# A change to a kernel

A Trainium2 kernel in raw Bass. Each change is traced through the code before it is run; then its result is given, and at the end why.

## The inputs

From the reference program:

~~~python
D_MODEL = 1024
BATCH = 1
SEQ = 2048
DEPTH = 1
DEC_BATCH = 8
DEC_SEQ = 1
PAST_LEN = 16384
PAGE_SIZE = 128
ML_HEADS = 4
ML_DK = D_MODEL // 8
ML_DV = D_MODEL // 8
ML_WIDTH = ML_HEADS * ML_DV
ML_QK_WIDTH = ML_HEADS * ML_DK
ML_CHUNK = 128
CM_HEADS = 4
CM_HEAD_DIM = D_MODEL // 8
CM_WIDTH = CM_HEADS * CM_HEAD_DIM
CM_CHUNK = 128
MIX_WIDTH = ML_WIDTH + CM_WIDTH
IN_SIZES = (ML_QK_WIDTH, ML_QK_WIDTH, ML_WIDTH, ML_WIDTH, ML_HEADS, ML_HEADS, CM_WIDTH, CM_WIDTH)
N_IN = sum(IN_SIZES)
D_FF = -(-8 * D_MODEL // (3 * 256)) * 256
N_MOD = 6
EPS = 1e-6
kernel_name = "hybrid_mlstm_chunkmlp_decode_step"
_drawn_inputs = setup_inputs
def setup_inputs(seed: int = 0) -> dict:
    key = jax.random.key(seed)
    ks = jax.random.split(key, 24)
    f = jnp.float32
    nrm = lambda k_, s: jax.random.normal(k_, s, f)
    inp = {}
    inp['x_prompt'] = nrm(ks[0], (BATCH, SEQ, D_MODEL))
    inp['x_sample'] = nrm(ks[1], (DEC_BATCH, DEC_SEQ, D_MODEL))
    inp['c_prompt'] = nrm(ks[2], (BATCH, D_MODEL))
    inp['c_sample'] = nrm(ks[3], (DEC_BATCH, D_MODEL))
    inp['state_mlstm_C'] = 0.5 * nrm(ks[4], (DEPTH, DEC_BATCH, ML_HEADS, ML_DV, ML_DK))
    inp['state_mlstm_n'] = 0.5 * nrm(ks[5], (DEPTH, DEC_BATCH, ML_HEADS, ML_DK))
    inp['state_mlstm_m'] = nrm(ks[6], (DEPTH, DEC_BATCH, ML_HEADS))
    inp['w_ada'] = nrm(ks[7], (DEPTH, D_MODEL, N_MOD * D_MODEL)) * D_MODEL ** -0.5
    inp['b_ada'] = 0.02 * nrm(ks[8], (DEPTH, N_MOD * D_MODEL))
    inp['g_norm1'] = 1.0 + 0.05 * nrm(ks[9], (DEPTH, D_MODEL))
    inp['w_in'] = nrm(ks[10], (DEPTH, D_MODEL, N_IN)) * D_MODEL ** -0.5
    f_bias = jnp.broadcast_to(jnp.linspace(3.0, 6.0, ML_HEADS, dtype=f), (DEPTH, ML_HEADS))
    i_bias = 0.1 * nrm(ks[11], (DEPTH, ML_HEADS))
    inp['b_gate'] = jnp.concatenate([i_bias, f_bias + 0.05 * nrm(ks[12], (DEPTH, ML_HEADS))], axis=-1)
    inp['g_mlstm_head'] = 1.0 + 0.05 * nrm(ks[13], (DEPTH, ML_HEADS, ML_DV))
    inp['ln_v_g'] = 1.0 + 0.05 * nrm(ks[14], (DEPTH, CM_HEADS, CM_HEAD_DIM))
    inp['ln_v_b'] = 0.02 * nrm(ks[15], (DEPTH, CM_HEADS, CM_HEAD_DIM))
    inp['w_s'] = nrm(ks[16], (DEPTH, CM_HEADS, CM_CHUNK, CM_CHUNK)) * CM_CHUNK ** -0.5
    inp['b_s'] = 1.0 + 0.1 * nrm(ks[17], (DEPTH, CM_HEADS, CM_CHUNK))
    inp['w_out'] = nrm(ks[18], (DEPTH, MIX_WIDTH, D_MODEL)) * MIX_WIDTH ** -0.5
    inp['g_norm2'] = 1.0 + 0.05 * nrm(ks[19], (DEPTH, D_MODEL))
    inp['w_gate_up'] = nrm(ks[20], (DEPTH, D_MODEL, 2 * D_FF)) * D_MODEL ** -0.5
    inp['w_down'] = nrm(ks[21], (DEPTH, D_FF, D_MODEL)) * D_FF ** -0.5
    inp['g_final'] = 1.0 + 0.05 * nrm(ks[22], (D_MODEL,))
    return inp
def setup_inputs(seed=0):
    import zlib
    import numpy as np
    out = dict(_drawn_inputs(seed))
    spreads = {}
    factors = {'g_mlstm_head': 4.37, 'ln_v_b': 2.856}
    for name, (base, spread) in spreads.items():
        noise = np.random.default_rng([zlib.crc32(name.encode()), seed]).standard_normal(out[name].shape)
        drawn = base * np.exp(spread * noise) if base else spread * noise
        out[name] = __import__('jax').numpy.asarray(drawn.astype(out[name].dtype))
    for name, factor in factors.items():
        out[name] = (out[name] * factor).astype(out[name].dtype)
    return out
~~~

## The kernel

This version passes the check below. Parts that the changes do not touch are left out, as marked.

~~~python
from contextlib import ExitStack
import concourse.bass as bass
from concourse import mybir
F32 = mybir.dt.float32
F32R = mybir.dt.float32r
BF16 = mybir.dt.bfloat16
ALU = mybir.AluOpType
ACT = mybir.ActivationFunctionType
AX = mybir.AxisListType
P = 128
D = 1024
KT = D // P
SEQ = 2048
BLK = 512
NBLK = SEQ // BLK
TT = BLK // P
H = 4
HW = H * P
NB = 8
R = NB + 1
NMOD = 6
DFF = 2816
FT = DFF // P
N_IN = 6 * HW + 2 * H
Q0, K0, V0, O0, GATE0 = 0, HW, 2 * HW, 3 * HW, 4 * HW
U0 = GATE0 + 2 * H
S0 = U0 + HW
# ... lines 28 to 34 stand in the diff
S_UP = S_OUT + N_OUT
S_DOWN = S_UP + 2 * FT
# ... lines 37 to 45 stand in the diff
UPW = DFF // 8
class Signal:
    def __init__(self, sem, per=0, before=0):
        self.sem, self.per, self.before = sem, per, before
    def at(self, blk, n):
        return blk * self.per + (self.before + n)
def hybrid_step(nc, x_prompt, x_sample, c_prompt, c_sample, state_C, state_n, state_m, w_ada, b_ada,
# ... lines 53 to 56 left out
    with ctx:
        base = 16512
        def place(name, shape, dt, at):
            return nc.alloc_sbuf_tensor_at(name, shape, dt, offset=base + at)
        top = [0]
        def new(name, shape, dt):
            n = 4 if dt != BF16 else 2
            for s in shape[1:]:
                n *= s
            at = top[0]
            top[0] += (n + 31) // 32 * 32
            return place(name, shape, dt, at), at
        hT_hi, HT = new("hT_hi", [P, KT, BLK], F32R)
        hT_lo, _ = new("hT_lo", [P, KT, BLK], F32R)
        act_hi, U = new("act_hi", [P, FT, BLK], F32R)
        act_lo, _ = new("act_lo", [P, FT, BLK], F32R)
        x_sb, X = new("x_sb", [P, TT, D], F32)
        x1, X1 = new("x1", [P, TT, D], F32)
        work, WK = new("work", [P, 4, BLK], F32)
        raw, _ = new("raw", [P, 2, KT, P], F32)
# ... lines 77 to 80 left out
        kT = place("kT", [P, H, BLK], F32, U + 8 * kb)
        vT = place("vT", [P, H, BLK], F32, U + 16 * kb)
        v_tm = place("v_tm", [P, TT, H, P], F32, U + 24 * kb)
        sigT = place("sigT", [P, H, BLK], F32, U + 32 * kb)
        uT = place("uT", [P, H, BLK], F32, U + 40 * kb)
# ... lines 86 to 92 stand in the diff
        E_sb = place("E_sb", [P, H, P], F32, X1)
# ... lines 94 to 98 left out
        R1 = place("R1", [P, BLK], F32, X1 + 12 * kb)
        CT, _ = new("CT", [P, H, P], F32)
        NT, _ = new("NT", [P, H], F32)
        mst, _ = new("mst", [P, TT + 1], F32)
        sel, _ = new("sel", [P, H, P], F32)
        last_row, _ = new("last_row", [P, P], F32)
        wT, _ = new("wT", [P, H, P], F32)
        bias_cm, _ = new("bias_cm", [P, H, P], F32)
        g_fin, _ = new("g_fin", [P, D], F32)
        mask, _ = new("mask", [P, P], BF16)
        identb, _ = new("identb", [P, P], BF16)
        ident, _ = new("ident", [P, P], F32)
        gw_hi, _ = new("gw_hi", [P, KT * 36 + 92], F32R)
        gw_lo, _ = new("gw_lo", [P, KT * 36 + 92], F32R)
        modT, _ = new("modT", [P, NMOD * KT], F32)
        prmT, _ = new("prmT", [P, NPR], F32)
        A1, _ = new("A1", [P, KT], F32)
        A2, _ = new("A2", [P, KT], F32)
        gb, _ = new("gb", [P, 1], F32)
        onecol, _ = new("onecol", [P, 1], F32)
# ... lines 119 to 125 stand in the diff
        dd, _ = new("dd", [P, 4, H], F32)
        SS, _ = new("SS", [P, TT, H], F32)
        SSm, _ = new("SSm", [P, TT, H], F32)
        rml, _ = new("rml", [P, TT, H], F32)
        bst, _ = new("bst", [P, H, 6], F32)
        MV, _ = new("MV", [P, TT, H, 2], F32)
        lnv, _ = new("lnv", [P, TT, H], F32)
        rln, _ = new("rln", [P, TT, H], F32)
# ... lines 134 to 164 left out
        bank = [ctx.enter_context(nc.psum_tensor(f"bank{i}", [P, 512], F32)) for i in range(8)]
# ... lines 166 to 171 stand in the diff
                sems[name] = ctx.enter_context(nc.semaphore(name))
            return sems[name]
        def signal(name, per, before=0):
            return Signal(sem(name), per, before)
# ... lines 176 to 178 left out
        slab_used = signal("slab_used", NSLAB, 1)
        evac = signal("evac", N_WIN + N_OUT + FT + KT, 1)
        gated = signal("gated", FT, 1)
        act_hi_done = signal("act_hi_done", FT)
        act_ready = signal("act_ready", FT)
# ... lines 184 to 196 stand in the diff
        gates_ps = signal("gates_ps", 1)
        row_n = signal("row_n", 1)
# ... lines 199 to 205 left out
        vtr = signal("vtr", TT)
        vtm_done = signal("vtm_done", TT)
        ktr = signal("ktr", TT)
        row_e = signal("row_e", 1)
        a_done = signal("a_done", TT)
        ktm_done = signal("ktm_done", TT)
# ... lines 212 to 215 left out
        num_done = signal("num_done", TT)
        den_read = signal("den_read", TT)
        ct_done = signal("ct_done", TT, 1)
        ssm_done = signal("ssm_done", 1)
        rml_done = signal("rml_done", 1)
        vstr = signal("vstr", TT)
        vstm_done = signal("vstm_done", TT)
# ... lines 223 to 233 stand in the diff
        ada_v = w_ada[0].rearrange("(k p) n -> p k n", p=P)
# ... lines 235 to 304 left out
        def _(pool):
# ... lines 306 to 338 left out
            power(sem("r2s"), sm["r"][:, :], sm["ms"][:, :], 1, NB)
            pool.wait_ge(sem("ms3s"), 1)
            power(sem("r3s"), sm["r"][:, :], sm["ms"][:, :], 1, NB)
# ... lines 342 to 344 left out
            pool.dma_start(x_sb[:, :, :], x_v[0]).then_inc(x_in.sem, 16)
            def root(blk, n):
# ... lines 347 to 353 stand in the diff
                    else:
# ... lines 355 to 361 left out
                              lnv[:, :, :].rearrange("p c h -> p (c h)"), TT * H, P)
# ... lines 363 to 373 stand in the diff
                    .then_inc(y_out.sem, 16)
# ... lines 375 to 380 stand in the diff
            pool_block(NBLK - 1, True)
            pool.dma_start(m_prompt[0].rearrange("o h -> h o"), mst[0:H, 0:1]).then_inc(sem("fin_out"), 16)
            pool.wait_ge(sem("fin_set"), 1)
            pool.dma_start(C_prompt[0, 0].rearrange("h e d -> e h d"),
                           work[:, 0].rearrange("p (h d) -> p h d", h=H)).then_inc(sem("fin_out"), 16)
            pool.dma_start(n_prompt[0, 0], work[0:H, 1, 0:P]).then_inc(sem("fin_out"), 16)
            pool.wait_ge(sem("fin_out"), 48)
        @block.scalar
        def _(act):
# ... lines 390 to 458 left out
            def split_hi(blk, s, used=True, j=0):
                act.wait_ge(raw_in[s % 2].sem, raw_in[s % 2].at(blk, 16 * (s // 2 + 1)) + j * 8)
# ... lines 461 to 482 stand in the diff
                act.wait_ge(row_n.sem, row_n.at(blk, 1))
                act.activation(rows[0:H, 3, :], rows[0:H, 2, :], ACT.Exp).then_inc(row_e.sem, 1)
                act.wait_ge(row_e.sem, row_e.at(blk, 1))
                act.activation(rows[0:H, 4, :], rows[0:H, 3, :], ACT.Ln, bias=1.0).then_inc(row_l.sem, 1)
            def gate_weights(blk):
                act.wait_ge(row_m.sem, row_m.at(blk, 1))
                for c in range(TT):
                    t = slice(c * P, (c + 1) * P)
                    act.activation(RT[32:32 + H, t], rows[0:H, 6, t], ACT.Exp, scale=-1.0,
                                   bias=mst[0:H, c:c + 1])
                    act.activation(RT[96:96 + H, t], RT[0:H, t], ACT.Exp,
                                   bias=R1[0:H, (c + 1) * P - 1:(c + 1) * P])
                act.activation(RT[64:64 + H, :], rows[0:H, 7, :], ACT.Exp, scale=-1.0)\
                    .then_inc(rt_ready.sem, 1)
            def chunk_a(blk, c):
# ... lines 498 to 500 left out
                act.activation(k_tm[:, :, :], T[0][:, :], ACT.Copy).then_inc(ktm_done.sem, 1)
# ... lines 502 to 504 left out
                for h in range(H):
                    ins = act.activation(E_sb[:, h, :], EP_[:, h * P:(h + 1) * P], ACT.Exp,
# ... lines 507 to 520 stand in the diff
                        gate_weights(blk)
                    elif step[:-1] == "V":
                        c = int(step[1])
                        act.wait_ge(vtr.sem, vtr.at(blk, c + 1))
# ... lines 525 to 536 stand in the diff
                    act.wait_ge(gated.sem, gated.at(blk, 0) + i)
                    act.activation(work[:, 2], G[0][:, :], ACT.Silu).then_inc(evac.sem, 1)
                    split_hi(blk, S_UP + 2, j=i * 2)
# ... lines 540 to 561 stand in the diff
        def _(ve):
            TH_CHAIN, BLK_CHAIN = 200, 400
            chain = signal("ve_chain", BLK_CHAIN, TH_CHAIN)
            at = {"blk": None, "n": 0}
            def link(ins):
                at["n"] += 1
                ins.then_inc(chain.sem, 1)
                if at["blk"] is None:
                    ve.wait_ge(chain.sem, at["n"])
                else:
                    ve.wait_ge(chain.sem, chain.at(at["blk"], at["n"]))
            def round_off(n):
                while at["n"] < n:
                    k = min(n - at["n"], 100)
                    ve.sem_inc(chain.sem, k)
                    at["n"] += k
                assert at["n"] == n, at["n"]
# ... lines 579 to 618 left out
                ve.tensor_scalar(sm["ms"][:, :], sm["ss"][:, :], 1.0 / D, EPS, ALU.mult, ALU.add)\
# ... lines 620 to 693 left out
            link(ve.tensor_copy(sm["ms"][:, :], sm["ss"][:, :]))
# ... lines 695 to 761 left out
            ve.tensor_copy(aTs[:, :, :].rearrange("p f b -> p (f b)"), T[0][:, 0:FT * NB])\
                .then_inc(sem("aT_set"), 1)
            residual(37, 5, [TH_DOWN + 3, TH_DOWN + 6], "x2s")
            sample_norm("ss3s", "ms3s", "r3s", g_fin[0:NB, :]).then_inc(sem("y_s"), 1)
            ve.wait_ge(sem("thin_out"), 80)
            round_off(TH_CHAIN)
            def split_lo(blk, s, j=0):
                ve.wait_ge(hi_done.sem, hi_done.at(blk, s + 1) + j)
                ve.tensor_tensor(w_lo[:, s % 2], raw[:, s % 2], w_hi[:, s % 2].bitcast(F32),
                                 ALU.subtract).then_inc(lo_done.sem, 1)
            def split_vector(dst_hi, dst_lo, src):
# ... lines 773 to 790 stand in the diff
                ve.memset(R1[:, :], 0.0)
# ... lines 792 to 830 left out
            def chunk_b(blk, c):
# ... lines 832 to 852 left out
                if c == TT - 1:
                    ve.tensor_scalar(SSm[:, :, :], SS[:, :, :], 1.0 / P, EPS, ALU.mult, ALU.add)\
                        .then_inc(ssm_done.sem, 1)
            def vs_stats(blk):
# ... lines 857 to 864 stand in the diff
                    link(ins)
                ve.tensor_scalar(lnv[:, :, :], MV[:, :, :, 1], EPS, None, ALU.add).then_inc(lnv_done.sem, 1)
            def vs_norm(blk):
                v = vs_tm[:, :, :, :].rearrange("p c h e -> p (c h) e")
                mean = MV[:, :, :, 0].rearrange("p c h -> p (c h)")
                link(ve.tensor_tensor(v, v, each_head(mean), ALU.subtract))
                ve.wait_ge(rln_done.sem, rln_done.at(blk, 1))
# ... lines 872 to 896 stand in the diff
                                                 scalar=prmT[:, PR_HEAD + h:PR_HEAD + h + 1],
                                                 in1=sigT[:, h, :], op0=ALU.mult, op1=ALU.mult))
                    ve.sem_inc(mix_read.sem, 1)
                    split_vector(mix_hi[:, h, :], mix_lo[:, h, :], work[:, 2 + h % 2])\
                        .then_inc(mix_ready.sem, 1)
            def add(blk, ev, src, u, c, j=0):
                ve.wait_ge(ztr.sem, ztr.at(blk, ev + 1) + j)
# ... lines 904 to 912 stand in the diff
                    add(blk, first, src, 0, i * (2 * P), j=i * 2)
                    for q in range(per):
                        split_lo(blk, slab0 + 2 * per + q + 1, j=i * (2 * per))
# ... lines 916 to 942 stand in the diff
                    ve.wait_ge(slab_used.sem, slab_used.at(blk, S_UP + 2) + i * 2)
                    ve.wait_ge(evac.sem, evac.at(blk, N_WIN + N_OUT + 1) + i)
                    ve.tensor_tensor(work[:, 3], work[:, 2], G[1][:, :], ALU.mult).then_inc(gated.sem, 1)
                    ve.wait_ge(act_hi_done.sem, act_hi_done.at(blk, 1) + i)
# ... lines 947 to 953 stand in the diff
# ... lines 954 to 958 left out
            ve.tensor_copy(work[0:H, 1, 0:P], T[1][0:H, 0:P]).then_inc(sem("fin_set"), 1)
        @block.tensor
        def _(pe):
            mm = pe.matmul
# ... lines 963 to 1060 left out
            def product(out, slot, rhs_hi, rhs_lo, tiles, start=True, stop=True, before_tile=None):
                for n, (k, r) in enumerate(tiles):
                    if before_tile is not None:
                        before_tile(k)
                    last = n == len(tiles) - 1
                    mm(out, w_lo[:, slot, k, :], rhs_hi[:, r, :], start=start and n == 0, stop=False)
                    mm(out, w_hi[:, slot, k, :], rhs_lo[:, r, :], start=False, stop=False)
                    ins = mm(out, w_hi[:, slot, k, :], rhs_hi[:, r, :], start=False, stop=stop and last)
                return ins
# ... lines 1070 to 1088 stand in the diff
                ins.then_inc(gates_ps.sem, 1)
# ... lines 1090 to 1094 left out
            def decays(blk):
                pe.wait_ge(col_done.sem, col_done.at(blk, 1))
# ... lines 1097 to 1105 stand in the diff
                if c == 0:
# ... lines 1107 to 1113 stand in the diff
                    pe.wait_ge(evac.sem, evac.at(blk, 3 * H))
                    pe.wait_ge(wd_done.sem, wd_done.at(blk, 1))
                else:
# ... lines 1117 to 1125 stand in the diff
                    mm(EP_[:, h * P:(h + 1) * P], sel[:, h, :], R1[:, t], start=False, stop=h == H - 1)
# ... lines 1127 to 1129 left out
            def chunk_b(blk, c):
                t = slice(c * P, (c + 1) * P)
                if c > 0:
# ... lines 1133 to 1139 stand in the diff
                pe.wait_ge(ct_done.sem, ct_done.at(blk, c))
# ... lines 1141 to 1144 left out
                pe.wait_ge(ktm_done.sem, ktm_done.at(blk, c + 1))
                for h in range(H):
                    mm(T[0][:, h * P:(h + 1) * P], k_tm[:, h, :], vg[:, h, :], start=True, stop=True)
                    ins = mm(T[1][:, h:h + 1], k_tm[:, h, :], col[:, c, 96 + h:97 + h], start=True,
# ... lines 1149 to 1176 stand in the diff
            def mix_slab(blk, s):
                slab_ready(blk, s)
                pe.wait_ge(evac.sem, evac.at(blk, max(s - 1, 0)))
                product(G[s % 2][:, :], s % 2, hT_hi, hT_lo, every).then_inc(slab_used.sem, 1)
            def to_tokens(blk, ev, u, n_ev, j=0):
                pe.wait_ge(evac.sem, evac.at(blk, n_ev) + j)
                pe.wait_ge(zadd.sem, zadd.at(blk, ev - 1) + j)
                for i in range(TT):
# ... lines 1185 to 1198 stand in the diff
            pe.sem_inc(h_ready.sem, 2)
            pe.sem_inc(evac.sem, 1)
            pe.sem_inc(gated.sem, 1)
# ... lines 1202 to 1209 stand in the diff
                        mix_slab(blk, step)
                    elif step in ("COL", "WD", "VST", "CMS", "ML"):
# ... lines 1212 to 1218 left out
                def out_gemm(n, u, i):
                    slab_ready(blk, S_OUT + n, i * 2)
                    pe.wait_ge(evac.sem, evac.at(blk, S_OUT + n - 1) + i * 2)
# ... lines 1222 to 1238 stand in the diff
                    product(G[1][:, :], 1, hT_hi, hT_lo, every).then_inc(slab_used.sem, 1)
                pe.wait_ge(act_ready.sem, act_ready.at(blk, FT))
                def down_gemm(n, u, i):
                    pe.wait_ge(evac.sem, evac.at(blk, N_WIN + N_OUT + FT + n - 1) + i * 2)
                    for q, (k0, k1) in enumerate(DOWN_K):
# ... lines 1244 to 1250 stand in the diff
            pe.transpose(T[1][0:H, 0:P], NT[:, :], ident[:, :]).then_inc(sem("fin_ps"), 1)
# ... lines 1252 to 1273 left out
~~~

## The check

Each version is built for the chip and then run in the instruction-level simulator with its race detector on. The run must end, and the outputs must be finite and agree with the reference within bounds. A version can fail by a data race, a semaphore race, a deadlock, NaN or inf, wrong values, a read of memory that it has not written, or a refusal by the build. The simulator fills memory that was never written with NaN and refuses most reads of bytes that still belong to an earlier tile. The race detector takes semaphore waits and drains, with what follows from them, as order. Queue order serves between TensorE's matmuls and transposes, except in the row-tile case below; on another engine it does not order a compute instruction's write after an earlier compute instruction's read, whatever the distance. It also counts as data races, when nothing orders them, two engines on one PSUM bank and 32-partition quadrant, reads included; two matmuls from different row tiles of one tiling mode into one bank and quadrant; and two Pool instructions in which different Q7 cores both read or both write the same 16 partitions, the cores being counted from each operand's start partition. A wait on an engine's compute instruction covers its earlier compute instructions. Most reads of SBUF or PSUM bytes last written under another tensor's name are refused, padding included.

## Change 1, to the kernel above

~~~diff
--- before.py
+++ after.py
@@ -28,7 +28,7 @@
 EPS = 1e-6
 QSCALE = float(P) ** -0.5
 MASKED = -1.0e30
-IN_COLS = [c0 + P * i for c0 in (V0, K0, Q0, S0, U0, O0) for i in range(H)]
+IN_COLS = [c0 + P * i for c0 in (V0, K0, Q0, S0, O0, U0) for i in range(H)]
 N_WIN = len(IN_COLS)
 N_OUT = KT
 S_OUT = N_WIN
@@ -37,9 +37,9 @@
 DOWN_K = [(0, 6), (6, 11), (11, 17), (17, 22)]
 ND = len(DOWN_K)
 NSLAB = S_DOWN + ND * KT
-PRE = [0, "R1", 1, "R2", 2, "R3", 3, "R4", 4, 5, "V0", 6, "V1", 7, "V2", 8, "V3", 9, "COL", 10, "WD", 11]
-MIX = ["A0", 12, 13, "B0", 14, 15, "A1", 16, 17, "B1", "VST", "A2", 18, "LN", 19, "B2", "A3", "CMS",
-       20, 21, "B3", 22, 23, "ML"]
+PRE = [0, 1, 2, 3, "R1", 4, "V0", "R2", 5, "V1", "R3", 6, "V2", 7, "R4", "V3", 8, 9, "COL", 10, "WD", 11]
+MIX = ["A0", 12, "B0", 13, "A1", 14, "B1", 15, "GV", "A2", 16, "B2", 17, "VST", 18, "A3", 19, "SO", "B3",
+       20, "LN", 21, "CMS", "CU0", "CU1", 22, "CU2", "ML", 23, "CU3"]
 PR_G1, PR_G2, PR_HEAD, PR_LNG = 0, 8, 16, 20
 NPR = 24
 DOWN_THIN = [(0, 8), (8, 16), (16, 22)]
@@ -86,7 +86,6 @@
         vsT = place("vsT", [P, H, BLK], F32, U + 48 * kb)
         mix_hi = place("mix_hi", [P, 2 * H, BLK], F32R, U + 56 * kb)
         mix_lo = place("mix_lo", [P, 2 * H, BLK], F32R, U + 72 * kb)
-        xn = place("xn", [P, TT, D], F32, U)
         rows = place("rows", [P, 8, BLK], F32, U + 32 * kb)
         vs_tm = place("vs_tm", [P, TT, H, P], F32, U + 56 * kb)
         hm = place("hm", [P, TT, H, P], F32, U + 16 * kb)
@@ -119,7 +118,10 @@
         onerow, _ = new("onerow", [P, P], F32)
         zrow, _ = new("zrow", [H, P], F32)
         half, _ = new("half", [P, 32], F32)
-        ssum, _ = new("ssum", [P, TT], F32)
+        junk, _ = new("junk", [P, D], BF16)
+        dg, _ = new("dg", [P, TT, P], F32)
+        ssum, _ = new("ssum", [P, 2, TT], F32)
+        ssall, _ = new("ssall", [P, TT], F32)
         msq, _ = new("msq", [P, TT], F32)
         rrt, _ = new("rrt", [P, TT], F32)
         WD, _ = new("WD", [P, TT, H], F32)
@@ -166,6 +168,9 @@
         G = bank[0:2]
         T = bank[2:4]
         SP_, EP_, N1, N2 = bank[4:8]
+        VST_BANK = [T[0], T[1], N1, N2]
+        CMS_BANK = [SP_, EP_, N1, N2]
+        NT_BANK = [SP_, EP_, N1, N2]
         sems = {}
         def sem(name):
             if name not in sems:
@@ -184,13 +189,13 @@
         ztr = signal("ztr", 2 * KT, 2)
         zadd = signal("zadd", 2 * KT, 2)
         x_in = signal("x_in", 16)
-        sq = signal("sq", 3)
+        squared = signal("squared", 4 * TT, TT)
         ms = signal("ms", 3, 1)
-        rs = signal("rs", 3)
-        xn_done = signal("xn_done", 2 * TT)
-        trx = signal("trx", 2 * KT)
-        h32 = signal("h32", 2 * KT)
-        h_ready = signal("h_ready", 2 * KT, 2)
+        rs = signal("rs", 3, 1)
+        dg_done = signal("dg_done", 2, 1)
+        trx = signal("trx", 2 * KT, KT)
+        h32 = signal("h32", 2 * KT, KT)
+        h_ready = signal("h_ready", 2 * KT, KT + 2)
         y_done = signal("y_done", 1)
         y_out = signal("y_out", 16)
         x1_free = signal("x1_free", 1)
@@ -223,11 +228,15 @@
         lnv_done = signal("lnv_done", 1)
         rln_done = signal("rln_done", 1)
         vn_done = signal("vn_done", 1)
+        gv_done = signal("gv_done", 1)
+        so_done = signal("so_done", 1)
         cms = signal("cms", H)
         hm_done = signal("hm_done", 1)
         hmtr = signal("hmtr", H)
-        mix_read = signal("mix_read", 2 * H)
-        mix_ready = signal("mix_ready", 2 * H)
+        mix_read = signal("mix_read", H)
+        cms_read = signal("cms_read", H)
+        mix_ready = signal("mix_ready", H)
+        cu_ready = signal("cu_ready", H)
         block = ctx.enter_context(nc.Block())
         def each_head(ap, n=P):
             return ap.unsqueeze(2).broadcast_to([ap.shape[0], ap.shape[1], n])
@@ -347,7 +356,6 @@
                 pool.wait_ge(ms.sem, ms.at(blk, n + 1))
                 power(rs.sem, rrt[:, :], msq[:, :], TT, P)
             def pool_block(blk, last):
-                root(blk, 0)
                 for c in range(TT):
                     if c == 0:
                         pool.wait_ge(col_done.sem, col_done.at(blk, 1))
@@ -363,11 +371,14 @@
                 pool.wait_ge(ssm_done.sem, ssm_done.at(blk, 1))
                 power(rml_done.sem, rml[:, :, :].rearrange("p c h -> p (c h)"),
                       SSm[:, :, :].rearrange("p c h -> p (c h)"), TT * H, P)
-                root(blk, 1)
-                if not last:
+                root(blk, 0)
+                if last:
+                    pool.sem_inc(x_in.sem, 16)
+                else:
                     pool.wait_ge(zadd.sem, zadd.at(blk, KT))
                     pool.dma_start(x_sb[:, :, :], x_v[bass.ds(blk + 1, 1)].rearrange("o p i d -> p (o i) d"))\
                         .then_inc(x_in.sem, 16)
+                root(blk, 1)
                 root(blk, 2)
                 pool.wait_ge(y_done.sem, y_done.at(blk, 1))
                 pool.dma_start(y_v[bass.ds(blk, 1)].rearrange("o p i d -> p (o i) d"), x1[:, :, :])\
@@ -375,6 +386,7 @@
                 pool.wait_ge(y_out.sem, y_out.at(blk, 16))
                 if not last:
                     pool.sem_inc(x1_free.sem, 1)
+            root(0, -1)
             pool.sem_inc(x1_free.sem, 1)
             with pool.Fori(0, NBLK - 1) as blk:
                 pool_block(blk, False)
@@ -461,22 +473,25 @@
                 if used:
                     act.wait_ge(slab_used.sem, slab_used.at(blk, s - 1) + j)
                 act.activation(w_hi[:, s % 2], raw[:, s % 2], ACT.Copy).then_inc(hi_done.sem, 1)
-            def norm_in(blk, n, x_tiles, a_col, b_col):
+            def squares(blk, n, x_tiles, c0=0, c1=D, part=0):
+                if n >= 0:
+                    act.wait_ge(ms.sem, ms.at(blk, n))
+                before = {-1: -TT, 0: part * TT, 1: 2 * TT, 2: 3 * TT}[n]
                 for i in range(TT):
-                    ins = act.activation(xn[:, i, :], x_tiles[:, i, :], ACT.Square,
-                                         accum_out=ssum[:, i:i + 1])
-                ins.then_inc(sq.sem, 1)
-                for k in range(KT):
-                    act.wait_ge(trx.sem, trx.at(blk, n * KT + k + 1))
-                    act.wait_ge(h_ready.sem, h_ready.at(blk, n * KT + k - 1))
-                    act.activation(work[:, k % 2], T[k % 2][:, :], ACT.Identity,
-                                   scale=a_col[:, k:k + 1], bias=b_col[:, k:k + 1])\
-                        .then_inc(h32.sem, 1)
+                    if n >= 0 or i > 0:
+                        act.wait_ge(squared.sem, squared.at(blk, before + i))
+                    act.activation(junk[:, c0:c1], x_tiles[:, i, c0:c1], ACT.Square,
+                                   accum_out=ssum[:, part, i:i + 1]).then_inc(squared.sem, 1)
+            def norm_tile(blk, n, k, a_col, b_col):
+                act.wait_ge(trx.sem, trx.at(blk, n * KT + k + 1))
+                act.wait_ge(h_ready.sem, h_ready.at(blk, n * KT + k - 1))
+                act.activation(work[:, 2 + k % 2], NT_BANK[k % 4][:, :], ACT.Identity,
+                               scale=a_col[:, k:k + 1], bias=b_col[:, k:k + 1]).then_inc(h32.sem, 1)
             def mix_slab(blk, s):
                 h = s % H
                 dst, f, scale = [(vT, ACT.Copy, 1.0), (kT, ACT.Copy, 1.0), (qT, ACT.Copy, QSCALE),
-                                 (vsT, ACT.Gelu_apprx_tanh, 1.0), (uT, ACT.Gelu_apprx_tanh, 1.0),
-                                 (sigT, ACT.Sigmoid, 1.0)][s // H]
+                                 (vsT, ACT.Copy, 1.0), (sigT, ACT.Copy, 1.0),
+                                 (uT, ACT.Gelu_apprx_tanh, 1.0)][s // H]
                 act.wait_ge(slab_used.sem, slab_used.at(blk, s + 1))
                 act.activation(dst[:, h, :], G[s % 2][:, :], f, scale=scale).then_inc(evac.sem, 1)
             def gate_log(blk):
@@ -507,14 +522,18 @@
                                          bias=col[:, c, h:h + 1])
                 ins.then_inc(e_done.sem, 1)
             def act_block(blk):
-                act.wait_ge(x_in.sem, x_in.at(blk, 16))
-                act.wait_ge(slab_used.sem, slab_used.at(blk, 0))
-                act.wait_ge(ms.sem, ms.at(blk, 0))
-                norm_in(blk, 0, x_sb, A1, modT[:, 0:KT])
                 for step in PRE + MIX:
                     if isinstance(step, int):
-                        split_hi(blk, step + 1)
+                        if step > 0:
+                            split_hi(blk, step + 1)
                         mix_slab(blk, step)
+                    elif step == "GV":
+                        act.wait_ge(evac.sem, evac.at(blk, 4 * H))
+                        act.activation(vsT[:, :, :], vsT[:, :, :], ACT.Gelu_apprx_tanh)\
+                            .then_inc(gv_done.sem, 1)
+                    elif step == "SO":
+                        act.wait_ge(evac.sem, evac.at(blk, 5 * H))
+                        act.activation(sigT[:, :, :], sigT[:, :, :], ACT.Sigmoid).then_inc(so_done.sem, 1)
                     elif step == "R2":
                         gate_log(blk)
                     elif step == "R4":
@@ -525,12 +544,20 @@
                         act.activation(v_tm[:, c], T[c % 2][:, :], ACT.Copy).then_inc(vtm_done.sem, 1)
                     elif step[:-1] == "A":
                         chunk_a(blk, int(step[1]))
-                with act.Fori(0, N_OUT // 2) as i:
+                with act.Fori(0, N_OUT // 2 - 1) as i:
                     for u in range(2):
                         split_hi(blk, S_OUT + u + 1, j=i * 2)
                         out_gate(blk, i, u, S_OUT + u + 1, 2, 0, modT, 2 * KT)
+                split_hi(blk, S_OUT + 7)
+                out_gate(blk, 3, 0, S_OUT + 1, 2, 0, modT, 2 * KT)
+                split_hi(blk, S_OUT + 8)
+                act.wait_ge(zadd.sem, zadd.at(blk, KT - 2))
+                squares(blk, 0, x1, 0, D - 2 * P, 0)
+                out_gate(blk, 3, 1, S_OUT + 2, 2, 0, modT, 2 * KT)
                 act.wait_ge(zadd.sem, zadd.at(blk, KT))
-                norm_in(blk, 1, x1, A2, modT[:, 3 * KT:4 * KT])
+                squares(blk, 0, x1, D - 2 * P, D, 1)
+                for k in range(KT):
+                    norm_tile(blk, 0, k, A2, modT[:, 3 * KT:4 * KT])
                 with act.Fori(0, FT) as i:
                     split_hi(blk, S_UP + 1, j=i * 2)
                     act.wait_ge(slab_used.sem, slab_used.at(blk, S_UP + 1) + i * 2)
@@ -540,22 +567,39 @@
                     act.wait_ge(gated.sem, gated.at(blk, 1) + i)
                     act.activation(act_hi[:, bass.ds(i, 1), :], work[:, 3:4, :], ACT.Copy)\
                         .then_inc(act_hi_done.sem, 1)
-                with act.Fori(0, KT // 2) as i:
-                    for u in range(2):
-                        for q in range(ND):
-                            split_hi(blk, S_DOWN + ND * u + q + 1, j=i * (2 * ND))
-                        out_gate(blk, i, u, S_DOWN + ND * (u + 1), 2 * ND, KT, modT, 5 * KT)
+                act.wait_ge(x_in.sem, x_in.at(blk, 32))
+                squares(blk, 1, x_sb)
+                def split_four(n, j=0):
+                    for q in range(ND):
+                        split_hi(blk, S_DOWN + ND * n + q + 1, j=j)
+                def next_tiles(ks):
+                    for k in ks:
+                        norm_tile(blk, 1, k, A1, modT[:, 0:KT])
+                split_four(0)
+                next_tiles(range(4))
+                out_gate(blk, 0, 0, S_DOWN + ND, 2 * ND, KT, modT, 5 * KT)
+                with act.Fori(0, 3) as i:
+                    split_four(1, i * (2 * ND))
+                    out_gate(blk, i, 1, S_DOWN + 2 * ND, 2 * ND, KT, modT, 5 * KT)
+                    split_four(2, i * (2 * ND))
+                    out_gate(blk, i, 2, S_DOWN + 3 * ND, 2 * ND, KT, modT, 5 * KT)
+                split_four(7)
+                next_tiles(range(4, 8))
+                out_gate(blk, 3, 1, S_DOWN + 2 * ND, 2 * ND, KT, modT, 5 * KT)
+                split_hi(blk, NSLAB + 1)
                 act.wait_ge(zadd.sem, zadd.at(blk, 2 * KT))
-                for i in range(TT):
-                    ins = act.activation(xn[:, i, :], x1[:, i, :], ACT.Square,
-                                         accum_out=ssum[:, i:i + 1])
-                ins.then_inc(sq.sem, 1)
+                squares(blk, 2, x1)
             def out_gate(blk, i, u, done, step, first, gates, g0):
                 act.wait_ge(slab_used.sem, slab_used.at(blk, done) + i * step)
                 act.wait_ge(ztr.sem, ztr.at(blk, first + u - 1) + i * 2)
-                act.activation(work[:, u], G[u][:, :], ACT.Copy,
+                act.activation(work[:, u % 2], G[u % 2][:, :], ACT.Copy,
                                scale=gates[:, bass.ds(i * 2 + (g0 + u), 1)]).then_inc(evac.sem, 1)
             split_hi(0, 0, used=False)
+            split_hi(0, 1, used=False)
+            act.wait_ge(x_in.sem, 16)
+            squares(0, -1, x_sb)
+            for k in range(KT):
+                norm_tile(0, -1, k, A1, modT[:, 0:KT])
             with act.Fori(0, NBLK) as blk:
                 act_block(blk)
         @block.vector
@@ -773,18 +817,22 @@
                 link(ve.tensor_copy(dst_hi, src))
                 return ve.tensor_tensor(dst_lo, src, dst_hi.bitcast(F32), ALU.subtract)
             def mean_square(blk, n):
-                ve.wait_ge(sq.sem, sq.at(blk, n + 1))
-                ve.tensor_scalar(msq[:, :], ssum[:, :], 1.0 / D, EPS, ALU.mult, ALU.add)\
-                    .then_inc(ms.sem, 1)
+                ve.wait_ge(squared.sem, squared.at(blk, {-1: 0, 0: 2 * TT, 1: 3 * TT, 2: 4 * TT}[n]))
+                sums = ssum[:, 0, :]
+                if n == 0:
+                    link(ve.tensor_tensor(ssall[:, :], ssum[:, 0, :], ssum[:, 1, :], ALU.add))
+                    sums = ssall[:, :]
+                ve.tensor_scalar(msq[:, :], sums, 1.0 / D, EPS, ALU.mult, ALU.add).then_inc(ms.sem, 1)
                 ve.wait_ge(rs.sem, rs.at(blk, n + 1))
-            def norm_in(blk, n, x_tiles):
+            def diagonals(blk, n):
                 mean_square(blk, n)
-                for i in range(TT):
-                    ve.tensor_scalar(xn[:, i, :], x_tiles[:, i, :], rrt[:, i:i + 1], None, ALU.mult)\
-                        .then_inc(xn_done.sem, 1)
-                for k in range(KT):
+                ve.tensor_tensor(dg[:, :, :], ident[:, :].unsqueeze(1).broadcast_to([P, TT, P]),
+                                 each_head(rrt[:, :]), ALU.mult).then_inc(dg_done.sem, 1)
+            def norm_tiles(blk, n, ks):
+                for k in ks:
                     ve.wait_ge(h32.sem, h32.at(blk, n * KT + k + 1))
-                    split_vector(hT_hi[:, k, :], hT_lo[:, k, :], work[:, k % 2]).then_inc(h_ready.sem, 1)
+                    split_vector(hT_hi[:, k, :], hT_lo[:, k, :], work[:, 2 + k % 2])\
+                        .then_inc(h_ready.sem, 1)
             def gate_sum(blk):
                 rI, rF, rN = (rows[0:H, i, :] for i in range(3))
                 ve.wait_ge(x1_free.sem, x1_free.at(blk, 1))
@@ -857,8 +905,8 @@
                 for c in range(TT):
                     ve.wait_ge(vstr.sem, vstr.at(blk, c + 1))
                     for h in range(H):
-                        ve.bn_stats(bst[:, h, :], T[c % 2][:, h * P:(h + 1) * P])
-                    link(ve.tensor_copy(vs_tm[:, c], heads(T[c % 2])))
+                        ve.bn_stats(bst[:, h, :], VST_BANK[c][:, h * P:(h + 1) * P])
+                    link(ve.tensor_copy(vs_tm[:, c], heads(VST_BANK[c])))
                     ve.sem_inc(vstm_done.sem, 1)
                     for h in range(H):
                         ins = ve.bn_aggr(MV[:, c, h, :], bst[:, h, :])
@@ -872,25 +920,25 @@
                 ve.tensor_tensor(v, v, each_head(rln[:, :, :].rearrange("p c h -> p (c h)")), ALU.mult)\
                     .then_inc(vn_done.sem, 1)
             def spatial(blk):
-                ve.wait_ge(evac.sem, evac.at(blk, 5 * H))
                 for h in range(H):
                     ve.wait_ge(cms.sem, cms.at(blk, h + 1))
-                    w2 = work[:, 2].rearrange("p (c t) -> p c t", c=TT)
-                    ins = ve.scalar_tensor_tensor(out=w2, in0=heads(T[h % 2]),
-                                                  scalar=prmT[:, PR_LNG + h:PR_LNG + h + 1],
-                                                  in1=bias_cm[:, h, :].unsqueeze(1).broadcast_to([P, TT, P]),
-                                                  op0=ALU.mult, op1=ALU.add)
-                    link(ins)
-                    ve.sem_inc(mix_read.sem, 1)
-                    link(ve.tensor_tensor(work[:, 3], work[:, 2], uT[:, h, :], ALU.mult))
-                    split_vector(mix_hi[:, H + h, :], mix_lo[:, H + h, :], work[:, 3])\
-                        .then_inc(mix_ready.sem, 1)
+                    out = vsT[:, h, :].rearrange("p (c t) -> p c t", c=TT)
+                    ve.scalar_tensor_tensor(out=out, in0=heads(CMS_BANK[h]),
+                                            scalar=prmT[:, PR_LNG + h:PR_LNG + h + 1],
+                                            in1=bias_cm[:, h, :].unsqueeze(1).broadcast_to([P, TT, P]),
+                                            op0=ALU.mult, op1=ALU.add).then_inc(cms_read.sem, 1)
+            def gate_u(blk, h):
+                ve.wait_ge(evac.sem, evac.at(blk, 5 * H + h + 1))
+                ve.wait_ge(cms_read.sem, cms_read.at(blk, h + 1))
+                link(ve.tensor_tensor(work[:, h % 2], vsT[:, h, :], uT[:, h, :], ALU.mult))
+                split_vector(mix_hi[:, H + h, :], mix_lo[:, H + h, :], work[:, h % 2])\
+                    .then_inc(cu_ready.sem, 1)
             def finish_heads(blk):
                 ve.wait_ge(rml_done.sem, rml_done.at(blk, 1))
                 v = hm[:, :, :, :].rearrange("p c h e -> p (c h) e")
                 ve.tensor_tensor(v, v, each_head(rml[:, :, :].rearrange("p c h -> p (c h)")), ALU.mult)\
                     .then_inc(hm_done.sem, 1)
-                ve.wait_ge(evac.sem, evac.at(blk, N_WIN))
+                ve.wait_ge(so_done.sem, so_done.at(blk, 1))
                 for h in range(H):
                     ve.wait_ge(hmtr.sem, hmtr.at(blk, h + 1))
                     link(ve.scalar_tensor_tensor(out=work[:, 2 + h % 2], in0=T[h % 2][:, :],
@@ -904,9 +952,11 @@
                 cols = bass.ds(c, P) if not isinstance(c, int) else slice(c, c + P)
                 ve.tensor_tensor(x1[:, :, cols], src[:, :, cols], heads(T[u]), ALU.add)\
                     .then_inc(zadd.sem, 1)
-            def output(blk, first, slab0, per, src):
+            def output(blk, first, slab0, per, src, tiles=None):
                 for q in range(per):
                     split_lo(blk, slab0 + q + 1)
+                if tiles is not None:
+                    tiles(range(4))
                 with ve.Fori(0, 3) as i:
                     for q in range(per):
                         split_lo(blk, slab0 + per + q + 1, j=i * (2 * per))
@@ -916,27 +966,33 @@
                     add(blk, first + 1, src, 1, i * (2 * P) + P, j=i * 2)
                 for q in range(per):
                     split_lo(blk, slab0 + 7 * per + q + 1)
+                if tiles is not None:
+                    tiles(range(4, 8))
                 add(blk, first + 6, src, 0, 6 * P)
                 add(blk, first + 7, src, 1, 7 * P)
             handlers = {"R1": gate_sum, "R3": gate_scans, "COL": gate_columns, "WD": decays,
                         "VST": vs_stats, "LN": vs_norm, "CMS": spatial, "ML": finish_heads}
-            ve.sem_inc(ms.sem, 1)
             split_lo(0, 0)
+            split_lo(0, 1)
+            diagonals(0, -1)
+            norm_tiles(0, -1, range(KT))
             with ve.Fori(0, NBLK) as blk:
                 at["blk"], at["n"] = blk, 0
-                ve.wait_ge(x_in.sem, x_in.at(blk, 16))
-                norm_in(blk, 0, x_sb)
                 for step in PRE + MIX:
                     if isinstance(step, int):
-                        split_lo(blk, step + 1)
+                        if step > 0:
+                            split_lo(blk, step + 1)
                     elif step in handlers:
                         handlers[step](blk)
                     elif step[0] == "A":
                         chunk_a(blk, int(step[1]))
                     elif step[0] == "B":
                         chunk_b(blk, int(step[1]))
+                    elif step[:-1] == "CU":
+                        gate_u(blk, int(step[2]))
                 output(blk, 0, S_OUT, 1, x_sb)
-                norm_in(blk, 1, x1)
+                diagonals(blk, 0)
+                norm_tiles(blk, 0, range(KT))
                 with ve.Fori(0, FT) as i:
                     for u in range(2):
                         split_lo(blk, S_UP + u + 1, j=i * 2)
@@ -947,7 +1003,10 @@
                     ve.tensor_tensor(act_lo[:, bass.ds(i, 1), :], work[:, 3:4, :],
                                      act_hi[:, bass.ds(i, 1), :].bitcast(F32), ALU.subtract)\
                         .then_inc(act_ready.sem, 1)
-                output(blk, KT, S_DOWN, ND, x1)
+                diagonals(blk, 1)
+                ve.wait_ge(slab_used.sem, slab_used.at(blk, S_DOWN))
+                output(blk, KT, S_DOWN, ND, x1, lambda ks: norm_tiles(blk, 1, ks))
+                split_lo(blk, NSLAB + 1)
                 mean_square(blk, 2)
                 for i in range(TT):
                     ins = ve.scalar_tensor_tensor(out=x1[:, i, :], in0=x1[:, i, :], scalar=rrt[:, i:i + 1],
@@ -1070,19 +1129,20 @@
             every = [(k, k) for k in range(KT)]
             def slab_ready(blk, s, j=0):
                 pe.wait_ge(lo_done.sem, lo_done.at(blk, s + 1) + j)
-            def norm_out(blk, n):
-                pe.wait_ge(xn_done.sem, xn_done.at(blk, (n + 1) * TT))
-                for k in range(KT):
-                    if k >= 2:
-                        pe.wait_ge(h32.sem, h32.at(blk, n * KT + k - 1))
+            def norm_out(blk, n, x_tiles, ks):
+                pe.wait_ge(dg_done.sem, dg_done.at(blk, n + 1))
+                for k in ks:
+                    if k >= 4:
+                        pe.wait_ge(h32.sem, h32.at(blk, n * KT + k - 3))
                     for i in range(TT):
-                        ins = pe.transpose(T[k % 2][:, i * P:(i + 1) * P], xn[:, i, k * P:(k + 1) * P],
-                                           ident[:, :])
+                        ins = mm(NT_BANK[k % 4][:, i * P:(i + 1) * P], x_tiles[:, i, k * P:(k + 1) * P],
+                                 dg[:, i, :], start=True, stop=True)
                     ins.then_inc(trx.sem, 1)
             def gates(blk):
+                pe.wait_ge(h32.sem, h32.at(blk, 0))
                 for k in range(KT):
                     w = slice(36 * k, 36 * k + P)
-                    pe.wait_ge(h_ready.sem, h_ready.at(blk, k + 1))
+                    pe.wait_ge(h_ready.sem, h_ready.at(blk, k + 1 - KT))
                     mm(EP_[:, :], gw_lo[:, w], hT_hi[:, k, :], start=k == 0, stop=False)
                     mm(EP_[:, :], gw_hi[:, w], hT_lo[:, k, :], start=False, stop=False)
                     ins = mm(EP_[:, :], gw_hi[:, w], hT_hi[:, k, :], start=False, stop=k == KT - 1)
@@ -1097,9 +1157,9 @@
                 pe.wait_ge(vtm_done.sem, vtm_done.at(blk, TT))
                 mm(T[1][:, 0:TT * H], last_row[:, :], col[:, :, 32:32 + H], start=True, stop=True)\
                     .then_inc(wd_ps.sem, 1)
-            def by_tokens(done, src, c, slot):
+            def by_tokens(done, src, c, out):
                 for h in range(H):
-                    ins = pe.transpose(T[slot][:, h * P:(h + 1) * P], src[:, h, c * P:(c + 1) * P],
+                    ins = pe.transpose(out[:, h * P:(h + 1) * P], src[:, h, c * P:(c + 1) * P],
                                        ident[:, :])
                 ins.then_inc(done.sem, 1)
             def v_tokens(blk, c):
@@ -1107,7 +1167,7 @@
                     pe.wait_ge(evac.sem, evac.at(blk, H))
                 if c >= 2:
                     pe.wait_ge(vtm_done.sem, vtm_done.at(blk, c - 1))
-                by_tokens(vtr, vT, c, c % 2)
+                by_tokens(vtr, vT, c, T[c % 2])
             def chunk_a(blk, c):
                 t = slice(c * P, (c + 1) * P)
                 if c == 0:
@@ -1117,9 +1177,9 @@
                     pe.wait_ge(ct_done.sem, ct_done.at(blk, c))
                     pe.wait_ge(den_read.sem, den_read.at(blk, c))
                     pe.wait_ge(p_ready.sem, p_ready.at(blk, c))
-                if c == 2:
-                    pe.wait_ge(vstm_done.sem, vstm_done.at(blk, TT))
-                by_tokens(ktr, kT, c, 0)
+                if c == 3:
+                    pe.wait_ge(vstm_done.sem, vstm_done.at(blk, 1))
+                by_tokens(ktr, kT, c, T[0])
                 mm(EP_[:, :], identb[:, :], mask[:, :].unsqueeze(1).broadcast_to([P, H, P]), start=True,
                    stop=False)
                 for h in range(H):
@@ -1133,7 +1193,7 @@
                     pe.wait_ge(num_done.sem, num_done.at(blk, c))
                 pe.wait_ge(p_ready.sem, p_ready.at(blk, c + 1))
                 if c == 3:
-                    pe.wait_ge(mix_read.sem, mix_read.at(blk, H))
+                    pe.wait_ge(vstm_done.sem, vstm_done.at(blk, TT))
                 for h in range(H):
                     mm(N1[:, h * P:(h + 1) * P], P_sb[:, h, :], v_tm[:, c, h, :], start=True, stop=True)
                     mm(EP_[:, h:h + 1], P_sb[:, h, :], onecol[:, :], start=True, stop=True)
@@ -1149,28 +1209,26 @@
                              stop=True)
                 ins.then_inc(b_done.sem, 1)
             def vs_tokens(blk):
-                pe.wait_ge(evac.sem, evac.at(blk, 4 * H))
-                pe.wait_ge(ct_done.sem, ct_done.at(blk, 2))
+                pe.wait_ge(gv_done.sem, gv_done.at(blk, 1))
+                pe.wait_ge(ct_done.sem, ct_done.at(blk, 3))
+                pe.wait_ge(num_done.sem, num_done.at(blk, 3))
                 for c in range(TT):
-                    if c >= 2:
-                        pe.wait_ge(vstm_done.sem, vstm_done.at(blk, c - 1))
-                    by_tokens(vstr, vsT, c, c % 2)
+                    by_tokens(vstr, vsT, c, VST_BANK[c])
             def spatial(blk):
                 pe.wait_ge(vn_done.sem, vn_done.at(blk, 1))
-                pe.wait_ge(ktm_done.sem, ktm_done.at(blk, 4))
-                pe.wait_ge(ct_done.sem, ct_done.at(blk, 3))
+                pe.wait_ge(num_done.sem, num_done.at(blk, TT))
+                pe.wait_ge(den_read.sem, den_read.at(blk, TT))
                 for h in range(H):
-                    if h >= 2:
-                        pe.wait_ge(mix_read.sem, mix_read.at(blk, h - 1))
                     for c in range(TT):
-                        ins = mm(T[h % 2][:, c * P:(c + 1) * P], vs_tm[:, c, h, :], wT[:, h, :],
+                        ins = mm(CMS_BANK[h][:, c * P:(c + 1) * P], vs_tm[:, c, h, :], wT[:, h, :],
                                  start=True, stop=True)
                     ins.then_inc(cms.sem, 1)
             def finish_heads(blk):
                 pe.wait_ge(hm_done.sem, hm_done.at(blk, 1))
+                pe.wait_ge(ct_done.sem, ct_done.at(blk, TT))
                 for h in range(H):
                     if h >= 2:
-                        pe.wait_ge(mix_read.sem, mix_read.at(blk, H + h - 1))
+                        pe.wait_ge(mix_read.sem, mix_read.at(blk, h - 1))
                     for c in range(TT):
                         ins = pe.transpose(T[h % 2][:, c * P:(c + 1) * P], hm[:, c, h, :], ident[:, :])
                     ins.then_inc(hmtr.sem, 1)
@@ -1185,14 +1243,18 @@
                     ins = pe.transpose(T[u][:, i * P:(i + 1) * P], work[:, u, i * P:(i + 1) * P],
                                        ident[:, :])
                 ins.then_inc(ztr.sem, 1)
-            def output(blk, first, e0, gemm):
+            def output(blk, first, e0, gemm, tiles=None):
                 gemm(0, 0, 0)
+                if tiles is not None:
+                    tiles(range(4))
                 with pe.Fori(0, 3) as i:
                     gemm(1, 1, i)
                     to_tokens(blk, first, 0, e0 + 1, j=i * 2)
                     gemm(2, 0, i)
                     to_tokens(blk, first + 1, 1, e0 + 2, j=i * 2)
                 gemm(7, 1, 0)
+                if tiles is not None:
+                    tiles(range(4, 8))
                 to_tokens(blk, first + 6, 0, e0 + 7)
                 to_tokens(blk, first + 7, 1, e0 + 8)
             pe.sem_inc(zadd.sem, 2)
@@ -1202,8 +1264,8 @@
             pe.sem_inc(ct_done.sem, 1)
             handlers = {"R1": gates, "COL": columns, "WD": decays, "VST": vs_tokens, "CMS": spatial,
                         "ML": finish_heads}
+            norm_out(0, -1, x_sb, range(KT))
             with pe.Fori(0, NBLK) as blk:
-                norm_out(blk, 0)
                 gates(blk)
                 for step in PRE + MIX:
                     if isinstance(step, int):
@@ -1222,17 +1284,17 @@
                     ready = None
                     if n == 0:
                         def ready(k):
-                            pe.wait_ge(mix_ready.sem, mix_ready.at(blk, (k + H) % (2 * H) + 1))
-                    order = [(k, k) for k in (4, 5, 6, 7, 0, 1, 2, 3)]
-                    product(G[u][:, :], u, mix_hi, mix_lo, order, before_tile=ready)\
+                            done = mix_ready if k < H else cu_ready
+                            pe.wait_ge(done.sem, done.at(blk, k % H + 1))
+                    product(G[u][:, :], u, mix_hi, mix_lo, every, before_tile=ready)\
                         .then_inc(slab_used.sem, 1)
                 output(blk, 0, N_WIN, out_gemm)
-                norm_out(blk, 1)
+                norm_out(blk, 0, x1, range(KT))
                 with pe.Fori(0, FT) as i:
                     slab_ready(blk, S_UP, i * 2)
                     pe.wait_ge(evac.sem, evac.at(blk, N_WIN + N_OUT) + i)
                     product(G[0][:, :], 0, hT_hi, hT_lo, every,
-                            before_tile=lambda k: pe.wait_ge(h_ready.sem, h_ready.at(blk, KT + k + 1)))\
+                            before_tile=lambda k: pe.wait_ge(h_ready.sem, h_ready.at(blk, k + 1)))\
                         .then_inc(slab_used.sem, 1)
                     slab_ready(blk, S_UP + 1, i * 2)
                     pe.wait_ge(gated.sem, gated.at(blk, 0) + i)
@@ -1244,7 +1306,8 @@
                         slab_ready(blk, S_DOWN + ND * n + q, i * (2 * ND))
                         product(G[u][:, :], q % 2, act_hi, act_lo, [(k - k0, k) for k in range(k0, k1)],
                                 start=q == 0, stop=q == ND - 1).then_inc(slab_used.sem, 1)
-                output(blk, KT, N_WIN + N_OUT + FT, down_gemm)
+                output(blk, KT, N_WIN + N_OUT + FT, down_gemm,
+                       lambda ks: norm_out(blk, 1, x_sb, ks))
             pe.wait_ge(zadd.sem, zadd.at(NBLK - 1, 2 * KT))
             for h in range(H):
                 pe.transpose(T[0][:, h * P:(h + 1) * P], CT[:, h, :], ident[:, :])
~~~

### Trace

1. The diff, in order.
- `IN_COLS`: gates O and U swap places. `PRE` and `MIX` are reordered, with new steps GV, SO and CU0..CU3.
- SBUF: `xn` goes. `junk`, `dg`, a two-part `ssum` and `ssall` are added.
- PSUM: `VST_BANK`, `CMS_BANK` and `NT_BANK` are named over existing banks.
- Signals: `squared`, `dg_done`, `gv_done`, `so_done`, `cms_read`, `cu_ready`, with new `before` values for `rs`, `trx`, `h32`, `h_ready`.
- Pool: `root(0, -1)` moves ahead of the loop, and the last block adds 16 to `x_in`.
- ACT: `squares`, `norm_tile`, deferred Gelu and Sigmoid, and slabs 0 and 1 split before the loop.
- VE: `diagonals`, `norm_tiles`, `spatial` into `vsT`, `gate_u`, and a prologue before the loop.
- PE: normalised transposes as matmuls with `dg`, new bank waits, and next-block tiles inside the down projection.

2. Space. `junk` takes 2048 B and `dg` 2048 B, and the statistics add about 32 B. Lines 94 to 98 and 134 to 164 are left out, so no total can be formed.

3. Are the normalisation counts consistent? `h_ready` has per 16 and before 10. PE adds 2, and prologue tile k on ACT waits `at(0, -8+k-1)` = k+1: 1 at k=0, 5 at k=4, 8 at k=7. Tile k-2 done gives 2+(k-1), which matches. Block tiles of n=0 wait 16·blk+9+k, again tile k-2. `gates` waits `at(blk, k+1-KT)` = 16·blk+3+k, the prior set's tile k. `trx` and `h32`, with before 8, give k+1 in the prologue. These counts agree.

4. Do sums and roots agree? `squared` gives 4 in the prologue and 16 per block: 4+4 for the two parts of n=0, 4 for n=1, 4 for n=2. `mean_square` waits at offsets 0, 8, 12 and 16. `ms` and `rs` reach 1 in the prologue, then gain 3 per block. `dg_done` reaches 1, then 2 per block, and PE waits `n+1`. A rewrite of `dg` follows all eight `h32`, hence PE's reads. Closed by those waits.

5. Can `x_sb` be overwritten early or waited for forever? Pool waits `zadd.at(blk, KT)` before the DMA. Earlier PE and ACT reads precede VE's adds through `h32` and `squared`. ACT waits 16·blk+32: 32 in block 0 and 80 in block 3. Four loads give 64 and `pool.sem_inc(x_in.sem, 16)` gives 80. That increment follows block 3's `col_done`, after block 2's wait for 64.

6. Banks. Tiles k≥4 wait `h32` for k-3, which frees bank k%4. `gates` waits for all tiles before writing `EP_`. VST waits `ct_done` 3 and `num_done` 3; A3 waits `vstm_done` 1 for T[0], and B3 waits 4 for the rest. CMS waits `num_done` 4 and `den_read` 4, with `p_ready` 4 already passed by B3. No two-engine overlap appears.

7. Do the reordered steps block one another? CU0..CU2 need slabs 20..22, each issued earlier in the common list, and CU3 follows 23. PE's ML waits `hm_done`, which VE reaches after CU2. Pool's position for the `lnv` root inside its chunk loop is in left-out lines, so its interplay with VST after B2 cannot be settled.

8. Slab traffic. The prologue splits slabs 0 and 1, and each block then splits 2..109, which is 108. The last block asks for slab `NSLAB + 1`. The sync loader is left out, so whether that load exists is not visible.

9. Aliases. `spatial` writes `vsT` after `vstr` has reached 4, so PE has read it. `mix_hi[:, 0:4]` covers `vs_tm`, and ML follows all four `cms`. `hT` is rewritten during the down projection after `slab_used.at(blk, S_DOWN)`. The work slots split cleanly: 2 and 3 for tiles, 0 and 1 for output.

10. Does the VE chain survive a prologue that links? The declaration is `TH_CHAIN, BLK_CHAIN = 200, 400` and `chain = signal("ve_chain", BLK_CHAIN, TH_CHAIN)`. After the thin phase, `round_off(TH_CHAIN)` sets the count to exactly 200. The change then adds `norm_tiles(0, -1, range(KT))` below it. Each of its tiles calls `split_vector`, whose body is `link(ve.tensor_copy(dst_hi, src))`. `at["blk"]` is still None, so these eight links increment to 201..208 and wait 201..208. They are ordered correctly themselves.

11. The loop then opens with `at["blk"], at["n"] = blk, 0`. The first link of block 0 increments the semaphore to 209 but waits `chain.at(0, 1)` = 201. That value was passed in the prologue. The tenth link reaches 218 and waits 210, met by the second link of the block. Every wait lags its instruction by eight increments. Any round-off at the block's end works from `at["n"]`, starting at 0, so it knows nothing of the excess. The printed lines between prologue and loop hold no compensating count.

12. Which access does that expose? In `gate_u`, `link(ve.tensor_tensor(work[:, h % 2], ...))` is followed by `link(ve.tensor_copy(dst_hi, src))` reading that slot, then a subtract reading `dst_hi`. Their only completion waits were the chain's. The same holds in `mean_square` for `ssall`, in block tiles for `hT_hi`, and in `vs_stats`, where `link(ve.tensor_copy(vs_tm[:, c], ...))` precedes `ve.sem_inc(vstm_done.sem, 1)`. There PE may rewrite the bank while VE still reads it. The Trainium skill's VectorE page states that the DRAIN does not make a same-engine read-after-write safe without a semaphore. The access is then unordered on every schedule, since no different increment supplies the missing order.

13. Is this instead a semaphore race? The increments all come from VE in sequence, and the thresholds lie below the count already reached. The defect is waits too low to cover their producers, so the exposed data accesses are what a detector meets. It would come in block 0, before the last block's possible loader question. The possible pool deadlock of step 7 rests on unseen lines and ranks lower. The forecast is a data race among linked VE instructions of the first block.

Verdict before the run: it fails with a data race (chance of passing: 4 in 100).

### Result

The version failed with a data race.

~~~text
RaceCondition: Single-core race (core 0)
READ(rows_68) without proper synchronization with prior op WRITE(rows_68) which is DVE instruction #188, but this READ is only synchronized with DVE instructions through #182.
Prior Instruction I-1890 : DVE TensorScalarPtr out=[dt.float32@rows_68_set+512:[[4096, 4], [1, 512]]] in=[dt.float32@bank5_set+16384:[[512, 4], [1, 512]], dt.float32@gb_95_set+32:[[1, 4], [1, 1]]] op0=AluOpType.add reverse0=False op1=AluOpType.bypass reverse1=False apply_transpose=False is_tensor_scalar_addr=False is_scalar_tensor_tensor=False is_tensor_tensor_scan=False negate_second_output=False  update:S[ve_chain]++1
Current Instruction I-1896 : DVE TensorScalarPtr wait:S[ve_chain]>=R[DVE_tmp_1893] out=[dt.float32@rows_68_set+1024:[[4096, 4], [1, 512]]] in=[dt.float32@rows_68_set+512:[[4096, 4], [1, 512]], -1, dt.float32@rows_68_set+512:[[4096, 4], [1, 512]]] op0=AluOpType.mult reverse0=False op1=AluOpType.min reverse1=False apply_transpose=False is_tensor_scalar_addr=False is_scalar_tensor_tensor=True is_tensor_tensor_scan=False negate_second_output=False  update:S[row_n]++1
~~~

## Trying a fix

Step 10 found it. The prologue's eight links on `ve_chain` leave `chain.at` eight too low, so the `row_n` instruction's READ of `rows_68`, needing DVE #188, is synchronized only through #182. The base must include those `KT` links; thin-phase rounding can stay at 200.

~~~diff
--- before.py
+++ after.py
@@ -606,5 +606,5 @@
         def _(ve):
             TH_CHAIN, BLK_CHAIN = 200, 400
-            chain = signal("ve_chain", BLK_CHAIN, TH_CHAIN)
+            chain = signal("ve_chain", BLK_CHAIN, TH_CHAIN + KT)
             at = {"blk": None, "n": 0}
             def link(ins):
~~~

The prologue links still count 201 to 208 and wait for those values. The first link of block 0 then makes 209 and waits 209, and each block still adds 400 once rounded, so every later wait matches its producer. No space changes. The risk lies in faults that the race hid: the loader's supply for `NSLAB + 1`, Pool's place for the `lnv` root, and bank reuse in the reordered steps, all partly resting on left-out lines. Chance of passing: 66 in 100.

The patched version stopped with an error in the simulator.

~~~text
RuntimeError: Attempt to update semaphore #111 x_in but it's being used by a software dma
~~~

### A second try, on top of the first

The first fault is gone: the run gets past the `rows_68` race and meets another fault that it hid. The message says that `x_in` is in use by a software DMA when an instruction tries to update it. Pool's loads into `x_sb` carry `.then_inc(x_in.sem, 16)`, and the change's `pool.sem_inc(x_in.sem, 16)` in the last block updates the same semaphore. Step 5 counted 64 + 16 = 80 correctly, but a plain update is not allowed there. Deleting it alone would leave ACT waiting for 80 with 64 given. A repair must supply ACT's fourth step from another semaphore. Pool can wait for the load at 16·blk+32 and then add 1 to `x_next`, as it does for `y_out` and `x1_free`; the last block only adds 1. No other printed `sem_inc` has a DMA's semaphore.

~~~diff
--- before.py
+++ after.py
@@ -190,4 +190,5 @@
         zadd = signal("zadd", 2 * KT, 2)
         x_in = signal("x_in", 16)
+        x_next = signal("x_next", 1)
         squared = signal("squared", 4 * TT, TT)
         ms = signal("ms", 3, 1)
@@ -373,10 +374,10 @@
                       SSm[:, :, :].rearrange("p c h -> p (c h)"), TT * H, P)
                 root(blk, 0)
-                if last:
-                    pool.sem_inc(x_in.sem, 16)
-                else:
+                if not last:
                     pool.wait_ge(zadd.sem, zadd.at(blk, KT))
                     pool.dma_start(x_sb[:, :, :], x_v[bass.ds(blk + 1, 1)].rearrange("o p i d -> p (o i) d"))\
                         .then_inc(x_in.sem, 16)
+                    pool.wait_ge(x_in.sem, x_in.at(blk, 32))
+                pool.sem_inc(x_next.sem, 1)
                 root(blk, 1)
                 root(blk, 2)
@@ -568,5 +569,5 @@
                     act.activation(act_hi[:, bass.ds(i, 1), :], work[:, 3:4, :], ACT.Copy)\
                         .then_inc(act_hi_done.sem, 1)
-                act.wait_ge(x_in.sem, x_in.at(blk, 32))
+                act.wait_ge(x_next.sem, x_next.at(blk, 1))
                 squares(blk, 1, x_sb)
                 def split_four(n, j=0):
~~~

`x_in` is now raised by DMAs alone and ends at 64. `x_next` gains 1 in each of four blocks, and ACT waits for blk+1. Pool's wait adds no cycle, because the load needs nothing more and `root(blk, 1)` already depends on ACT's squares of `x_sb`. ACT reaches the landed data through Pool's wait. One more semaphore is used. The main remaining risk is the loader's supply for `NSLAB + 1` in the last block, in left-out lines. Chance of passing: 77 in 100.

The patched version passed the check.

The pass confirms both patches together under the check; the patched version was not run on a chip. They cure the faults: the chain's waits reach their own links again, and ACT's fourth step comes from `x_next`. Pool now stands at each load's completion, before a root that needed it anyway. The second try says that a repair must use another semaphore; that is too strict, since one more real load in the last block would also raise `x_in` to 80 (not run). The base `TH_CHAIN + KT` is not asserted after the prologue, so another link there would bring the lag back.

## Why change 1 failed

`link` raises `ve_chain` on its instruction and waits for a value computed from `at["n"]`, so the loop's base must equal the increments already made, the rounding included. That rule comes from the code; the missing order comes from the message. Before the change `norm_in` linked only inside the loop, after the reset, and nothing linked behind `round_off(TH_CHAIN)`.

The second rule comes from the simulator: a semaphore that software DMAs raise may not be raised by `sem_inc`. Before the change each of the four blocks waited for one real load, and no padding was needed. The Trainium skill's DMA page likewise advises a dedicated semaphore for DMA; whether a chip would refuse the mixed use was not run. Its VectorE page reports stale same-engine read-after-write without a semaphore, so pairs such as `gate_u`'s product and copy are exposed on a chip too (not run).

The trace in hindsight. The forecast was right. Steps 10 and 11 decided it: eight uncounted links, 209 against a wait for 201, 218 against 210; all recount correctly. Step 12 named later victims (`gate_u`, `mean_square`, `vs_stats`); the reported pair lies earlier, in the row computation, with the same cause.

Step 5 counted the `x_in` padding correctly to 80 but did not ask whether that semaphore may be raised so. The run after the first patch shows that it may not, a fault that the race had hidden. Steps 2, 7 and 8 rested on left-out lines. The patched version keeps the added buffers, the step order and `NSLAB + 1`, so its pass settles those doubts for the check.

To carry over. When work that increments a counted semaphore is hoisted in front of a loop, check that the loop's base value includes every hoisted increment. When a last iteration has no software DMA to raise a count, do not pad that DMA's semaphore with `sem_inc`; one repair is to signal the consumer through a semaphore that no DMA raises.
